# A change to a kernel

A Trainium2 kernel in raw Bass for eight cores. Each change is traced through the code before it is run; then its result is given, and at the end why.

## The inputs

From the reference program:

~~~python
D_MODEL = 1024
BATCH = 8
SEQ = 2048
DEPTH = 4
CHUNK = 64
D_MIX = D_MODEL
D_MLSTM = D_MIX // 2
D_POOL = D_MIX - D_MLSTM
N_MLSTM_HEADS = 4
HEAD_DIM = D_MLSTM // N_MLSTM_HEADS
POOL_WINDOWS = (2, 4, 8, 16)
N_POOL_GROUPS = len(POOL_WINDOWS)
POOL_GROUP_DIM = D_POOL // N_POOL_GROUPS
CONV_WIDTH = 4
D_FF = 4 * D_MODEL
OFF_Q = 0
OFF_K = OFF_Q + D_MLSTM
OFF_V = OFF_K + D_MLSTM
OFF_G = OFF_V + D_MLSTM
OFF_O = OFF_G + 2 * N_MLSTM_HEADS
OFF_P = OFF_O + D_MLSTM
D_IN = OFF_P + D_POOL
ALPHA = (2.0 * DEPTH) ** 0.25
BETA = (8.0 * DEPTH) ** -0.25
LN_EPS = 1e-5
def setup_inputs(seed: int = 0) -> dict:
    key = jax.random.key(seed)
    ks = jax.random.split(key, 16)
    L = DEPTH
    nrm = jax.random.normal
    x = nrm(ks[0], (BATCH, SEQ, D_MODEL), jnp.float32)
    w_in = nrm(ks[1], (L, D_MODEL, D_IN), jnp.float32) * D_MODEL ** -0.5
    b_i = 0.1 * nrm(ks[2], (L, N_MLSTM_HEADS), jnp.float32)
    b_f = jnp.linspace(3.0, 6.0, N_MLSTM_HEADS, dtype=jnp.float32)[None] + 0.1 * nrm(ks[3], (L, N_MLSTM_HEADS), jnp.float32)
    b_gate = jnp.concatenate([b_i, b_f], axis=-1)
    w_conv = nrm(ks[4], (L, CONV_WIDTH, 2 * D_MLSTM), jnp.float32) * CONV_WIDTH ** -0.5
    hn_g = 1.0 + 0.02 * nrm(ks[5], (L, D_MLSTM), jnp.float32)
    w_pool = nrm(ks[6], (L, N_POOL_GROUPS, POOL_GROUP_DIM, POOL_GROUP_DIM), jnp.float32) * POOL_GROUP_DIM ** -0.5
    pool_scale = 1.0 + 0.02 * nrm(ks[7], (L, D_POOL), jnp.float32)
    w_out = nrm(ks[8], (L, D_MIX, D_MODEL), jnp.float32) * (D_MIX ** -0.5) * BETA
    ln1_g = 1.0 + 0.02 * nrm(ks[9], (L, D_MODEL), jnp.float32)
    ln1_b = 0.02 * nrm(ks[10], (L, D_MODEL), jnp.float32)
    w_ff1 = nrm(ks[11], (L, D_MODEL, D_FF), jnp.float32) * D_MODEL ** -0.5
    w_ff2 = nrm(ks[12], (L, D_FF, D_MODEL), jnp.float32) * (D_FF ** -0.5) * BETA
    ln2_g = 1.0 + 0.02 * nrm(ks[13], (L, D_MODEL), jnp.float32)
    ln2_b = 0.02 * nrm(ks[14], (L, D_MODEL), jnp.float32)
    return {"x": x, "w_in": w_in, "b_gate": b_gate, "w_conv": w_conv, "hn_g": hn_g,
            "w_pool": w_pool, "pool_scale": pool_scale, "w_out": w_out,
            "ln1_g": ln1_g, "ln1_b": ln1_b, "w_ff1": w_ff1, "w_ff2": w_ff2,
            "ln2_g": ln2_g, "ln2_b": ln2_b}
~~~

## The kernel

This version passes the check below. Parts that the changes do not touch are left out, as marked.

~~~python
import math
from collections import namedtuple
from contextlib import ExitStack
import numpy as np
import concourse.bass as bass
import concourse.mybir as mybir
from concourse.bass_utils import run_bass_kernel_spmd
F32 = mybir.dt.float32
BF16 = mybir.dt.bfloat16
AF = mybir.ActivationFunctionType
ALU = mybir.AluOpType
AX = mybir.AxisListType
S = 2048
D = 1024
DIN = 2568
DFF = 4096
NSEG = 4
SEG = 512
ALPHA = (2.0 * 4) ** 0.25
LN_EPS = 1e-5
LNK = math.log(128.0 ** -0.5)
FRING = 3
MRING = 2
FBANKS = (0, 1, 2, 3, 4, 5, 6, 7)
MBANKS = (0, 1, 2, 3, 4, 5, 6, 7)
LEAD = 2.5
CALM = 1.0
LATE = 4.0
DMA_US = 7.5
DMA_LAT = 3.0
DVE_FROM = 1
ROWS_US = 7.0
GT_AT = (1, 2, 4)
X_AT = (6.0, 46.0, 56.0, 66.0)
X_STEP = 2.6
M_AT = (15.0, 20.0, 32.0, 38.0, 26.0)
Step = namedtuple("Step", "kind l s i b banks sq")
Want = namedtuple("Want", "kind l s i b")
def blocks(L):
    out = [(0, (0,)), (0, (1,)), (0, (2, 3))]
    for l in range(1, L):
        out += [(l, (0, 1)), (l, (2, 3))]
    return out
def mixer_stream(l, s):
    w = []
    def add(*kinds):
        for kind, i in kinds:
            w.append(Want(kind, l, s, i, -1))
    first = (l, s) == (0, 0)
    add(("gate", 0), ("o", 0), ("o", 1), ("o", 2), ("o", 3), ("proj", 0), ("proj", 1), ("gt0", 0))
    for t in range(8):
        if 0 < t < 7:
            add(("proj", t + 1))
        if l < DVE_FROM:
            add(("conv", t))
        else:
            add(("dconv", t), ("silu", t))
        if t in GT_AT:
            add(("gt%d" % (GT_AT.index(t) + 1), 0))
        if first and t % 2 == 0:
            add(("pool", t // 2))
        if first and t % 2 == 1:
            add(("pmap", t // 2))
    add(("ktr", 0), ("v", 0), ("s", 0))
    if not first:
        add(("pool", 0))
    for c in range(4):
        if c < 3:
            add(("ktr", c + 1), ("v", c + 1))
        add(("oo", c), ("dc", c))
        if c:
            add(("ht", c - 1))
        if c < 3:
            add(("s", c + 1))
            if not first:
                add(("pool", c + 1))
        add(("hn", c))
        if not first:
            add(("pmap", c))
    add(("outp", 0), ("outp", 1), ("outp", 2), ("ht", 3))
    add(*(("outp", c) for c in range(3, 8)))
    return w
def norm_stream(which, l, s, last):
    w = []
    for c in range(4):
        if which == 0:
            w += [Want("cast0", l, s, c, -1), Want("tr0", l, s, c, -1)]
            continue
        if c == 0:
            w.append(Want("lns%d" % which, l, s, 0, -1))
        if c < 3:
            w.append(Want("lns%d" % which, l, s, c + 1, -1))
        w.append(Want("lna%d" % which, l, s, c, -2 if last else -1))
        if not last:
            w.append(Want("tr%d" % which, l, s, c, -1))
    return w
# ... lines 97 to 111 left out
N_BANKS = {"dconv": 0, "silu": 0, "gt2": 2, "oo": 2, "dc": 2, "gt0": 0, "hn": 0, "cast0": 0, "lns1": 0, "lna1": 0, "lns2": 0, "lna2": 0}
U = 0.2157
PE_US = {"gate": 8 * U, "o": 8 * U, "pool": 8 * U, "proj": 8 * U, "v": 8 * U, "outp": 8 * U, "f1": 8 * U, "f2": 8 * U, "conv": 4 * U,
         "pmap": U, "gt1": 0.13, "gt2": 0.34, "gt3": 0.22, "ktr": 0.22, "s": 0.22, "oo": 0.45, "dc": 0.24, "ht": 0.22, "tr0": 0.45, "tr1": 0.45, "tr2": 0.45}
SEM = 0.12
def parts(x):
# ... lines 118 to 120 left out
    if k == "o":
        return [("ACT", 1.9 if i == 0 else 0.6, ["PE"], 1)]
# ... lines 123 to 134 left out
    if k == "proj" and l >= DVE_FROM:
# ... lines 136 to 141 left out
    if k == "proj":
        return [("POOL", 2.9, [("conv", l, s, i - 2, "PE")] if i >= 2 else [], 0),
# ... lines 144 to 170 left out
    if k == "cast0":
        n = s * 4 + i - 2
        return [("DVE", 1.1, [("tr0", 0, n // 4, n % 4, "PE")] if n >= 0 else [], 0)]
# ... lines 174 to 178 left out
def needs(x):
    k, l, s, i = x.kind, x.l, x.s, x.i
    if k == "gate":
        return [("tr2", l - 1, s, 3, "ACT") if l else ("tr0", 0, s, 3, "ACT")]
    if k == "gt1":
        return [("gt0", l, s, 0, "DVE")]
    if k == "gt2":
        return [("gt1", l, s, 0, "ACT")]
    if k == "gt3":
        return [("gt2", l, s, 0, "ACT")]
    if k == "pmap":
        return [("pool", l, s, i, "DVE")]
    if k == "conv":
        return [("proj", l, s, i, "ACT"), ("proj", l, s, i, "DG")]
    if k in ("ktr", "s"):
        return [("conv" if l < DVE_FROM else "silu", l, s, 7, "ACT")]
    if k == "oo":
        return [("s", l, s, i, "DVE"), ("v", l, s, i, "DVE"), ("dc", l, s, i - 1, "ACT") if i else ("gt2", l, s, 0, "ACT")]
    if k == "dc":
        return [("ktr", l, s, i, "ACT"), ("v", l, s, i, "DVE")]
    if k == "ht":
        return [("hn", l, s, i, "ACT")]
    if k == "outp":
        return [("ht", l, s, i % 4, "DVE"), ("pmap", l, s, 3, "ACT")]
    if k == "tr0":
        return [("cast0", l, s, i, "DVE")]
    if k in ("tr1", "tr2"):
        return [("lna" + k[2], l, s, i, "ACT")]
    if k == "f1":
        return [("tr1", l, s, 3, "ACT")]
    if k == "f2":
        return [("f1", l, s, (i[0], j), "SQ") for j in range(8)]
    return []
M_LAST = (("o", 3), ("proj", 3), ("proj", 7), ("pool", 3), ("v", 3), ("outp", 3), ("outp", 7))
M_FIRST = {("o", 0): 0, ("proj", 0): 1, ("proj", 4): 2, ("v", 0): 3, ("pool", 0): 4, ("outp", 0): 5, ("outp", 4): 6}
def x_at(x):
    return X_AT[x.s] + (X_STEP * x.i if x.s == 0 else 0.0)
def m_slot(i):
    if i < 5:
        return (("m", 0), ("m", 1), ("f", 0), ("f", 2), ("f", 1))[i]
    return "m", (i + 1) % MRING
def m_use(i):
    return 0 if i < 5 else (i - 5) // MRING + 1
def m_next(x):
    return "f" if (x.l, x.s) == (0, 0) and (x.kind, x.i) in (("proj", 7), ("v", 3), ("pool", 3)) else "m"
def f_last(x, segs):
    if x.s != segs[-1]:
        return False
    return (x.kind == "f1" and x.i[1] in (3, 7)) or (x.kind == "f2" and x.i[2] == 3)
def schedule(L):
    blks = blocks(L)
    norm1, norm2, mixer, mlp = [], [], [], []
    for s in range(NSEG):
        norm1 += norm_stream(0, 0, s, False)
    order = [(l, s) for l in range(L) for s in range(NSEG)]
# ... lines 234 to 236 left out
    per_seg = len(mixer) // len(order)
# ... lines 238 to 245 left out
    after = {}
# ... lines 247 to 252 left out
    free = dict.fromkeys(("PE", "ACT", "DVE", "POOL", "SP", "DMA"), 0.0)
    bank_free = [0.0] * 8
# ... lines 255 to 258 left out
    idle = 0.0
    def need_time(deps):
        t = 0.0
        for d in deps:
            if d not in end:
                return None
            t = max(t, end[d] + SEM)
        return t
    def banks_of(n, x):
        pool = FBANKS if n == "mlp" else MBANKS
        return sorted(pool, key=lambda bk: (bank_free[bk], bk))[:N_BANKS.get(x.kind, 1)]
    def start_of(n, x):
        if x.kind in PE_US:
# ... lines 272 to 288 left out
        deps = []
# ... lines 290 to 296 left out
        if t is not None and x.kind in ("lna1", "lna2") and rows not in (None, (x.kind, x.l)):
# ... lines 298 to 306 left out
        at = {n: start_of(n, x) for n, x in heads}
# ... lines 308 to 324 left out
        banks = []
# ... lines 326 to 329 left out
        if x.kind in PE_US:
# ... lines 331 to 347 left out
        for eng, us, deps, frees in parts(x):
# ... lines 349 to 377 left out
    def __init__(self, eng):
        self.eng = eng
        self.seen = {}
    def wait_ge(self, sem, value):
        if value > 0 and self.seen.get(id(sem), 0) < value:
            self.eng.wait_ge(sem, value)
            self.seen[id(sem)] = value
def build(depth=4):
    L = depth
    nc = bass.Bass("TRN2", target_bir_lowering=False)
    x_d = nc.dram_tensor("x", [S, D], F32, kind="ExternalInput").ap()
    w_in_d = nc.dram_tensor("w_in", [L, D, DIN], F32, kind="ExternalInput").ap()
    b_gate_d = nc.dram_tensor("b_gate", [L, 8], F32, kind="ExternalInput").ap()
    w_conv_d = nc.dram_tensor("w_conv", [L, 4, D], F32, kind="ExternalInput").ap()
    hn_g_d = nc.dram_tensor("hn_g", [L, 512], F32, kind="ExternalInput").ap()
    w_pool_d = nc.dram_tensor("w_pool", [L, 4, 128, 128], F32, kind="ExternalInput").ap()
    pool_scale_d = nc.dram_tensor("pool_scale", [L, 512], F32, kind="ExternalInput").ap()
    w_out_d = nc.dram_tensor("w_out", [L, D, D], F32, kind="ExternalInput").ap()
    ln_d = [nc.dram_tensor(n, [L, D], F32, kind="ExternalInput").ap() for n in ("ln1_g", "ln1_b", "ln2_g", "ln2_b")]
    w_ff1_d = nc.dram_tensor("w_ff1", [L, D, DFF], F32, kind="ExternalInput").ap()
    w_ff2_d = nc.dram_tensor("w_ff2", [L, DFF, D], F32, kind="ExternalInput").ap()
    y_d = nc.dram_tensor("y", [S, D], F32, kind="ExternalOutput").ap()
    gscr_d = nc.dram_tensor("gscr", [L, NSEG, 8, SEG], F32, kind="Internal").ap()
# ... lines 401 to 408 left out
        if st.kind in ("lna1", "lna2"):
# ... lines 410 to 419 left out
    with ExitStack() as es:
        def sb(name, shape, dt):
            return es.enter_context(nc.sbuf_tensor(name, shape, dt))
        def sem(name):
            return es.enter_context(nc.semaphore(name))
        XF = sb("XF", [128, 16, D], F32)
        XB = sb("XB", [128, 8, S], BF16)
        H = sb("H", [128, 8, 1024], BF16)
        FR = [sb(f"FR{i}", [128, 8, 512], BF16) for i in range(FRING)]
        MR = [sb(f"MR{i}", [128, 8, 512], BF16) for i in range(MRING)]
        QT = sb("QT", [128, 4, 512], BF16)
        KT = sb("KT", [128, 4, 512], BF16)
        YM = sb("YM", [128, 4, 512], BF16)
        YP = sb("YP", [128, 4, 512], BF16)
        LNG = sb("LNG", [128, D], F32)
        LNB = sb("LNB", [128, D], F32)
        XH = [sb(f"XH{i}", [128, D], BF16) for i in range(2)]
        UQ = [sb(f"UQ{i}", [128, 516], BF16) for i in range(2)]
        CA0 = sb("CA0", [128, 512], F32)
        DG = [CA0[:, 256 * i:256 * i + 256].bitcast(BF16).rearrange("p (a c) -> p a c", c=128) for i in range(2)]
        PB = [sb(f"PB{i}", [128, 528], BF16) for i in range(2)]
        WS = sb("WS", [128, 512], F32)
        G8 = WS[0:8, :]
        CA = [CA0[:, :], WS[:, :]]
        DF = [sb(f"DF{i}", [128, 512], BF16) for i in range(2)]
        KTOK = [sb(f"KTOK{i}", [128, 4, 128], BF16) for i in range(2)]
        VP = [sb(f"VP{i}", [128, 4, 129], BF16) for i in range(2)]
        AT = [sb(f"AT{i}", [128, 4, 128], BF16) for i in range(2)]
        HN = sb("HN", [128, 4, 128], BF16)
        C = sb("C", [128, 4, 129], F32)
        CB = sb("CB", [128, 4, 129], BF16)
        GI = sb("GI", [16, 128], F32)
        GF = sb("GF", [16, 128], F32)
        NA = sb("NA", [16, 128], F32)
        GM = sb("GM", [16, 4], F32)
        ROW = sb("ROW", [1, 32], F32)
        MFULL = sb("MFULL", [1, 4, 5], F32)
        MC = sb("MC", [1, 16], F32)
        TR = sb("TR", [1, 16], F32)
        SCR = sb("SCR", [1, 16], F32)
        NMC = sb("NMC", [16, 2], F32)
        SCB = sb("SCB", [128, 16], F32)
        ET = sb("ET", [128, 16], F32)
        THRT = sb("THRT", [128, 16], F32)
        BST = sb("BST", [128, 4, 6], F32)
        MV = [sb(f"MV{i}", [128, 4, 2], F32) for i in range(2)]
        DN = sb("DN", [128, 4], F32)
        DN2 = sb("DN2", [128, 4], F32)
        VE = [sb(f"VE{i}", [128, 4], F32) for i in range(2)]
        SS = [sb(f"SS{i}", [128, 4], F32) for i in range(2)]
        MN = [sb(f"MN{i}", [128, 4], F32) for i in range(2)]
        NB = [sb(f"NB{i}", [128, 4], F32) for i in range(2)]
        LST = {w: sb(f"LST{w}", [128, 2, 6], F32) for w in (1, 2)}
        LMV = {w: [sb(f"LMV{w}{i}", [128, 2], F32) for i in range(2)] for w in (1, 2)}
        LVE = {w: [sb(f"LVE{w}{i}", [128, 1], F32) for i in range(2)] for w in (1, 2)}
        LRS = {w: [sb(f"LRS{w}{i}", [128, 1], F32) for i in range(2)] for w in (1, 2)}
        HALO = sb("HALO", [128, 8, 4], BF16)
        PHALO = sb("PHALO", [128, 4, 16], BF16)
        WSC = sb("WSC", [128, 4], F32)
        CS = sb("CS", [128, 16], F32)
        IDENTB = sb("IDENTB", [128, 128], BF16)
        IDENTF = sb("IDENTF", [128, 128], F32)
        MASK = sb("MASK", [128, 128], BF16)
        ONESR = sb("ONESR", [16, 128], F32)
        NHALF = sb("NHALF", [128, 4], F32)
        INVC = sb("INVC", [128, 16], F32)
        PRM2T = sb("PRM2T", [128, 8 * L], F32)
        WCVT = sb("WCVT", [128, 32 * L], F32)
        BG = sb("BG", [8, 4], F32)
        WP = [sb(f"WP{i}", [128, 4, 128], BF16) for i in range(1)]
        GW = sb("GW", [128, 8, 8], BF16)
        PS = [es.enter_context(nc.psum_tensor(f"PS{i}", [128, 512], F32)) for i in range(8)]
        PRMS = H[:, 0, 0:512].bitcast(F32).rearrange("p (a c) -> p a c", c=128)
        ONESF = LNG[:, 0:128]
        full = [sem(f"bank_full{i}") for i in range(8)]
        f_landed = [sem(f"mlp_w_landed{i}") for i in range(FRING)]
# ... lines 496 to 506 left out
        consts_made = sem("consts_made")
        params_made = sem("params_made")
# ... lines 509 to 513 left out
        pool_dg = sem("pool_dg")
        act_ca = sem("act_ca")
        dve_cv = sem("dve_cv")
# ... lines 517 to 546 left out
        MI = {"o": 0, "q": 1, "k": 2, "v": 3, "p": 4, "wo0": 5, "wo1": 6}
        MCOL = {"q": 0, "k": 512, "v": 1024, "o": 1544, "p": 2056}
        def gate_v(l, s, k):
            return 19 * (l * 4 + s) + l + 1 + k
        def xb_in(q, l, s):
            if l == 0:
                q.wait_ge(act_xb[0], s * 4 + 4)
            else:
                q.wait_ge(act_xb[2], ((l - 1) * 4 + s) * 4 + 4)
        def done(q, kind, l, s, i):
            b, u = bank_at[(kind, l, s, i)][-1]
            q.wait_ge(full[b], u + 1)
        def uq_read(q, l, s, i):
            g = l * 4 + s
            if i < 2 and g == 0:
                return
            pl, ps_ = (l, s) if i >= 2 else prior(l, s)
            if pl < DVE_FROM:
                done(q, "conv", pl, ps_, (i - 2) % 8)
            else:
                q.wait_ge(dve_cv, 3 * ((pl * 4 + ps_) * 8 + (i - 2) % 8 - 32 * DVE_FROM) + 3)
        def prior(l, s):
            return divmod(l * 4 + s - 1, 4)
        def f_tiles():
            for l, segs in blks:
                for qq in range(4):
                    for i in range(2):
                        c0 = qq * 1024 + i * 512
                        yield w_ff1_d[l][:, c0:c0 + 512].rearrange("(k p) n -> p k n", p=128)
                    for i in range(2):
                        yield w_ff2_d[l][qq * 1024:(qq + 1) * 1024, i * 512:(i + 1) * 512].rearrange("(k p) n -> p k n", p=128)
        def m_tiles():
            for l in range(L):
                for s in range(NSEG):
                    for n in ("o", "q", "k", "v", "p"):
                        yield w_in_d[l][:, MCOL[n]:MCOL[n] + 512].rearrange("(k p) n -> p k n", p=128)
                    for i in range(2):
                        yield w_out_d[l][:, i * 512:(i + 1) * 512].rearrange("(k p) n -> p k n", p=128)
        def pool_program():
# ... lines 586 to 589 left out
            def fill_f(i):
                if i < len(ft):
                    e.dma_start(out=FR[i % FRING][:, :, :], in_=ft[i]).then_inc(f_landed[i % FRING], 16)
            def fill_m(i):
                if i < len(mt):
                    ring, j = m_slot(i)
                    if ring == "m":
                        e.dma_start(out=MR[j][:, :, :], in_=mt[i]).then_inc(m_landed[j], 16)
                    else:
                        e.dma_start(out=FR[j][:, :, :], in_=mt[i]).then_inc(f_landed[j], 16)
            def fill_gw(l):
                with nc.allow_non_contiguous_dma(reason="gate weights, 32B rows"):
                    e.dma_start(out=GW[:, :, :], in_=w_in_d[l][:, 1536:1544].rearrange("(k p) n -> p k n", p=128)).then_inc(gw_landed, 16)
            def fill_wp(l):
                e.dma_start(out=WP[0][:, :, :], in_=w_pool_d[l].rearrange("g c d -> c g d")).then_inc(wp_landed, 16)
            fill_m(0)
            fill_gw(0)
            fill_m(1)
            fill_wp(0)
            for nm in (4, 2, 3):
                fill_m(nm)
            nm = 5
            e.memset(ONESR[:], 1.0).then_inc(consts_made, 1)
            e.memset(NHALF[:], -0.5).then_inc(consts_made, 1)
            e.memset(ONESF, 1.0).then_inc(consts_made, 1)
            for t in range(16):
                e.memset(INVC[:, t:t + 1], 1.0 / (t + 1)).then_inc(consts_made, 1)
            q.wait_ge(consts_made, 3)
            for dst, op in ((IDENTF, ALU.is_equal), (IDENTB, ALU.is_equal), (MASK, ALU.is_ge)):
                e.affine_select(out=dst[:], in_=ONESF, pattern=[[1, 128]], compare_op=op, fill=0.0, base=0,
                                channel_multiplier=-1).then_inc(consts_made, 1)
            q.wait_ge(consts_made, 22)
            for kind, l, s, i, b, banks, sq in steps:
                g = l * 4 + s
                if kind == "gate":
# ... lines 625 to 631 left out
                elif kind == "proj":
                    t = i
                    n = g * 8 + t
                    uq_read(q, l, s, t)
                    q.wait_ge(params_made, 2)
                    if s == 0:
                        e.memset(UQ[t % 2][:, 0:3], 0.0).then_inc(pool_uqh, 1)
                    else:
                        q.wait_ge(pool_halo, n - 8 + 1)
                        e.tensor_copy(out=UQ[t % 2][:, 0:3], in_=HALO[:, t, 0:3]).then_inc(pool_uqh, 1)
                    if l < DVE_FROM:
                        for j in range(4):
                            c = l * 32 + j * 8 + t
                            ins = e.tensor_scalar(out=DG[t % 2][:, j, :], in0=IDENTB[:, :], scalar1=WCVT[:, c:c + 1], scalar2=None, op0=ALU.mult)
                        ins.then_inc(pool_dg, 1)
                    q.wait_ge(act_uq, n + 1)
                    q.wait_ge(pool_uqh, n + 1)
                    e.tensor_copy(out=HALO[:, t, 0:3], in_=UQ[t % 2][:, 512:515]).then_inc(pool_halo, 1)
                elif kind == "pool":
                    n = g * 4 + i
# ... lines 652 to 692 left out
        def sp_program():
            q, e = Queue(nc.sync), nc.sync
            def load_x(s):
                for c in range(4):
                    t = s * 4 + c
                    e.dma_start(out=XF[:, t, :], in_=x_d[t * 128:(t + 1) * 128, :]).then_inc(x_landed[s] if s else x0_landed[c], 16)
            def load_g(r):
                kind, l = runs[r]
                a = 0 if kind == "lna1" else 2
                e.dma_start(out=LNG[:, :], in_=ln_d[a][l:l + 1, :].to_broadcast([128, D])).then_inc(rows_landed, 16)
            def load_b(r):
                kind, l = runs[r]
                a = 1 if kind == "lna1" else 3
                e.dma_start(out=LNB[:, :], in_=ln_d[a][l:l + 1, :].to_broadcast([128, D])).then_inc(rows_landed, 16)
            load_x(0)
            for kind, l, s, i, b, banks, sq in steps:
                g = l * 4 + s
                if kind == "gate":
# ... lines 711 to 713 left out
                    if g:
                        q.wait_ge(dve_gate, gate_v(*prior(l, s), 19))
                    e.dma_start(out=GI[0:16, :], in_=gscr_d[l, s, 0:4, :].rearrange("g (c t) -> (g c) t", t=128)).then_inc(gi_landed, 16)
                    e.dma_start(out=GF[0:16, :], in_=gscr_d[l, s, 4:8, :].rearrange("g (c t) -> (g c) t", t=128)).then_inc(gf_landed, 16)
                    if g == 0:
                        for xs in range(1, NSEG):
                            load_x(xs)
                        q.wait_ge(consts_made, 22)
                        load_g(0)
                        load_b(0)
# ... lines 724 to 737 left out
        def pe_program():
            q, e = Queue(nc.tensor), nc.tensor
            emptied = {}
            def bank(bu, by, value):
                b, u = bu
                if b in emptied:
                    q.wait_ge(*emptied[b])
                emptied[b] = (by, value)
                return PS[b]
            def use_m(g, name):
                i = g * 7 + MI[name]
                ring, j = m_slot(i)
                q.wait_ge((m_landed if ring == "m" else f_landed)[j], 16 * (m_use(i) + 1))
                return (MR if ring == "m" else FR)[j]
            f_base = {}
            def use_f(b, qq, i):
                n = b * 16 + qq * 4 + i
                if n == len(blks) * 16 - 1:
                    m = L * NSEG * 7
                    q.wait_ge(m_landed[m_slot(m)[1]], 16 * (m_use(m) + 1))
                    return MR[m_slot(m)[1]]
                q.wait_ge(f_landed[n % FRING], 16 * (n // FRING + 2))
                return FR[n % FRING]
            q.wait_ge(consts_made, 22)
            for kind, l, s, i, b, banks, sq in steps:
                g = l * 4 + s
                tok = slice(s * SEG, (s + 1) * SEG)
                if kind == "gate" and g == 0:
# ... lines 766 to 768 left out
                    e.transpose(out=PS[2][:, 0:8 * L], in_=PRMS[0:8 * L, 0, :], identity=IDENTF[0:8 * L, 0:8 * L])
                    e.transpose(out=PS[2][:, 128:128 + 32 * L], in_=PRMS[0:32 * L, 1, :], identity=IDENTF[0:32 * L, 0:32 * L]).then_inc(params_made, 1)
                    emptied[2] = (params_made, 3)
                if kind == "gate":
# ... lines 773 to 778 left out
                elif kind in ("o", "pool", "proj"):
                    if kind == "o":
# ... lines 781 to 785 left out
                    else:
                        W, h = use_m(g, "q" if i < 4 else "k"), i % 4
                        if l < DVE_FROM:
                            ps = bank(banks[0], act_uq, g * 8 + i + 1)
                        else:
                            ps = bank(banks[0], act_ca, g * 8 + i + 1 - 32 * DVE_FROM)
# ... lines 792 to 816 left out
                elif kind == "conv":
# ... lines 818 to 820 left out
                    q.wait_ge(pool_dg, g * 8 + i + 1)
                    for j in range(4):
                        ins = e.matmul(ps[:, :], lhsT=DG[i % 2][:, j, :], rhs=UQ[i % 2][:, j:j + 512], start=j == 0, stop=j == 3)
# ... lines 824 to 830 left out
                elif kind == "v":
                    W = use_m(g, "v")
# ... lines 833 to 870 left out
                elif kind == "outp":
                    hf, c = divmod(i, 4)
                    W = use_m(g, "wo%d" % hf)
# ... lines 874 to 890 left out
                elif kind == "f1":
                    qq, j = i
                    W = use_f(b, qq, j // 4)
# ... lines 894 to 898 left out
                elif kind == "f2":
                    qq, hf, c = i
                    W = use_f(b, qq, 2 + hf)
# ... lines 902 to 908 left out
        def act_program():
            q, e = Queue(nc.scalar), nc.scalar
            def bank(bu):
                b, u = bu
                q.wait_ge(full[b], u + 1)
                return PS[b]
# ... lines 915 to 919 left out
            for kind, l, s, i, b, banks, sq in steps:
                g = l * 4 + s
                if kind in ("lna1", "lna2"):
                    w = int(kind[3])
                    n = g * 4 + i
                    if not (w == 2 and l == L - 1):
# ... lines 926 to 928 left out
                        else:
# ... lines 930 to 972 left out
                elif kind == "pmap":
                    c = 4 * L + l * 4 + i
                    ps = bank(banks[0])
                    q.wait_ge(params_made, 2)
                    if g:
                        done(q, "outp", *prior(l, s), 7)
                    e.activation(out=YP[:, i, :], in_=ps[:, :], func=AF.Identity, scale=PRM2T[:, c:c + 1]).then_inc(act_yp, 1)
                elif kind == "proj":
# ... lines 981 to 983 left out
                    if n >= 2:
                        q.wait_ge(pool_halo, n - 1)
                    e.activation(out=UQ[i % 2][:, 3:515], in_=ps[:, :], func=AF.Identity).then_inc(act_uq, 1)
                    if l >= DVE_FROM:
                        c = l * 32 + 24 + i
                        if l == DVE_FROM and s == 0:
                            done(q, "conv", l - 1, 3, 7)
                        q.wait_ge(act_silu, n - 1)
                        q.wait_ge(dve_df, g * 4)
                        q.wait_ge(g8_stored, 16 * (g + 1))
                        e.activation(out=CA[i % 2], in_=ps[:, :], func=AF.Identity, scale=WCVT[:, c:c + 1]).then_inc(act_ca, 1)
                elif kind == "silu":
                    n = g * 8 + i
                    done(q, "oo", *prior(l, s), 3)
                    q.wait_ge(dve_cv, 3 * (n - 32 * DVE_FROM) + 3)
# ... lines 999 to 1032 left out
                elif kind == "f1":
# ... lines 1034 to 1040 left out
                    else:
                        q.wait_ge(params_made, 1)
                    h = H[:, j, p:p + 512]
                    e.activation(out=h, in_=ps[:, :], func=AF.Relu).then_inc(act_hr, 1)
# ... lines 1045 to 1047 left out
        def dve_program():
            q, e = Queue(nc.vector), nc.vector
            def bank(bu):
                b, u = bu
                q.wait_ge(full[b], u + 1)
                return PS[b]
            q.wait_ge(consts_made, 22)
            for kind, l, s, i, b, banks, sq in steps:
                g = l * 4 + s
                if kind == "cast0":
# ... lines 1058 to 1064 left out
                    e.tensor_copy(out=XH[n % 2][:, :], in_=XF[:, n, :]).then_inc(dve_xh0, 1)
                elif kind == "gate" and s == 0:
                    if g == 0:
                        q.wait_ge(params_made, 1)
                        e.tensor_copy(out=PRM2T[:, 0:8 * L], in_=PS[2][:, 0:8 * L])
                        e.tensor_copy(out=WCVT[:, 0:32 * L], in_=PS[2][:, 128:128 + 32 * L]).then_inc(params_made, 2)
                    q.wait_ge(dve_gate, gate_v(l - 1, 3, 19) if l else 0)
                    e.memset(MFULL[0:1, :, :], 0.0).then_inc(dve_gate, 1)
                    q.wait_ge(dve_gate, gate_v(l, 0, 0))
                elif kind == "gt0":
                    q.wait_ge(act_gate, 6 * g + 3)
                    e.tensor_tensor_scan(out=NA[:, :], data0=ONESR[:, :], data1=GF[:, :], initial=0.0, op0=ALU.mult, op1=ALU.add).then_inc(dve_gate, 1)
                    q.wait_ge(gi_landed, 16 * (g + 1))
                    q.wait_ge(dve_gate, gate_v(l, s, 1))
                    e.tensor_tensor(out=GI[:, :], in0=GI[:, :], in1=NA[:, :], op=ALU.add).then_inc(dve_gate, 1)
                    q.wait_ge(dve_gate, gate_v(l, s, 2))
                    e.tensor_reduce(out=GM[:, 2:3], in_=GI[:, :], axis=AX.X, op=ALU.max).then_inc(dve_gate, 1)
                    e.tensor_scalar(out=GM[:, 0:1], in0=NA[:, 127:128], scalar1=-1.0, scalar2=None, op0=ALU.mult).then_inc(dve_gate, 1)
                    q.wait_ge(dve_gate, gate_v(l, s, 4))
                    e.tensor_tensor(out=GM[:, 1:2], in0=GM[:, 2:3], in1=GM[:, 0:1], op=ALU.add).then_inc(dve_gate, 1)
# ... lines 1085 to 1114 left out
                elif kind == "gt3":
# ... lines 1116 to 1120 left out
                    q.wait_ge(dve_gate, gate_v(l, s, 18))
                    e.tensor_tensor(out=THRT[:, :], in0=THRT[:, :], in1=THRT[:, :], op=ALU.mult).then_inc(dve_gate, 1)
                elif kind == "pool":
                    n = g * 4 + i
# ... lines 1125 to 1129 left out
                    if l >= DVE_FROM:
# ... lines 1131 to 1141 left out
                    if c0:
                        m = l * 4 + i
                        q.wait_ge(dve_first, 2 * m)
                        e.tensor_tensor(out=CS[:, 0:c0], in0=WS[:, 0:c0], in1=INVC[:, 0:c0], op=ALU.mult).then_inc(dve_first, 1)
                        q.wait_ge(dve_first, 2 * m + 1)
                        e.tensor_tensor(out=DF[i % 2][:, 0:c0], in0=CS[:, 0:c0], in1=pb[:, 16:16 + c0], op=ALU.subtract).then_inc(dve_first, 1)
                    e.scalar_tensor_tensor(out=DF[i % 2][:, c0:512], in0=WS[:, c0:512], scalar=1.0 / win, in1=pb[:, 16 + c0:528],
                                           op0=ALU.mult, op1=ALU.subtract).then_inc(dve_df, 1)
                elif kind == "dconv":
                    n = g * 8 + i
                    m = n - 32 * DVE_FROM
                    q.wait_ge(act_uq, n + 1)
                    q.wait_ge(pool_uqh, n + 1)
                    q.wait_ge(act_ca, m + 1)
                    for j in range(3):
                        c = l * 32 + j * 8 + i
                        q.wait_ge(dve_cv, 3 * m + j)
                        e.scalar_tensor_tensor(out=CA[i % 2], in0=UQ[i % 2][:, j:j + 512], scalar=WCVT[:, c:c + 1], in1=CA[i % 2],
                                               op0=ALU.mult, op1=ALU.add).then_inc(dve_cv, 1)
                elif kind == "v":
                    n = g * 4 + i
# ... lines 1163 to 1288 left out
_NAMES = ["x", "w_in", "b_gate", "w_conv", "hn_g", "w_pool", "pool_scale", "w_out",
          "ln1_g", "ln1_b", "w_ff1", "w_ff2", "ln2_g", "ln2_b"]
def kernel(**inputs):
    arrs = {k: np.ascontiguousarray(np.asarray(inputs[k], dtype=np.float32)) for k in _NAMES}
    B = arrs["x"].shape[0]
    L = arrs["w_in"].shape[0]
    nc = build(depth=L)
    in_maps = []
    for b in range(B):
        m = {k: arrs[k] for k in _NAMES if k != "x"}
        m["x"] = np.ascontiguousarray(arrs["x"][b])
        in_maps.append(m)
    res = run_bass_kernel_spmd(nc, in_maps, core_ids=list(range(B)))
    return np.stack([res.results[b]["y"] for b in range(B)], axis=0).astype(np.float32)
~~~

## The check

Each version is built for the chip and then run in the instruction-level simulator with its race detector on. The run must end, and the outputs must be finite and agree with the reference within bounds. A version can fail by a data race, a semaphore race, a deadlock, NaN or inf, wrong values, a read of memory that it has not written, or a refusal by the build. The simulator fills memory that was never written with NaN and refuses most reads of bytes that still belong to an earlier tile.

## Change 1, to the kernel above

~~~diff
--- before.py
+++ after.py
@@ -28,12 +28,13 @@
 LATE = 4.0
 DMA_US = 7.5
 DMA_LAT = 3.0
-DVE_FROM = 1
+DVE_FROM = 2
 ROWS_US = 7.0
 GT_AT = (1, 2, 4)
-X_AT = (6.0, 46.0, 56.0, 66.0)
+GT_FIRST = (3, 4, 6)
+X_AT = (6.0, 60.0, 105.0, 113.0)
 X_STEP = 2.6
-M_AT = (15.0, 20.0, 32.0, 38.0, 26.0)
+M_AT = (20.0, 26.5, 40.0, 46.5, 33.5)
 Step = namedtuple("Step", "kind l s i b banks sq")
 Want = namedtuple("Want", "kind l s i b")
 def blocks(L):
@@ -47,23 +48,25 @@
         for kind, i in kinds:
             w.append(Want(kind, l, s, i, -1))
     first = (l, s) == (0, 0)
-    add(("gate", 0), ("o", 0), ("o", 1), ("o", 2), ("o", 3), ("proj", 0), ("proj", 1), ("gt0", 0))
+    os = [("o", c) for c in range(4)]
+    add(*(os + [("gate", 0)] if first else [("gate", 0)] + os))
+    add(("proj", 0), ("proj", 1), ("gt0", 0))
     for t in range(8):
         if 0 < t < 7:
             add(("proj", t + 1))
-        if l < DVE_FROM:
+        if l * 4 + s < DVE_FROM:
             add(("conv", t))
         else:
             add(("dconv", t), ("silu", t))
-        if t in GT_AT:
-            add(("gt%d" % (GT_AT.index(t) + 1), 0))
-        if first and t % 2 == 0:
+        at = GT_FIRST if first else GT_AT
+        if t in at:
+            add(("gt%d" % (at.index(t) + 1), 0))
+        if first and t % 2 == 1:
             add(("pool", t // 2))
-        if first and t % 2 == 1:
-            add(("pmap", t // 2))
+            if t > 1:
+                add(("pmap", t // 2 - 1))
     add(("ktr", 0), ("v", 0), ("s", 0))
-    if not first:
-        add(("pool", 0))
+    add(("pmap", 3) if first else ("pool", 0))
     for c in range(4):
         if c < 3:
             add(("ktr", c + 1), ("v", c + 1))
@@ -119,7 +122,7 @@
     if k == "gate":
         return [("ACT", 0.67, ["PE"], 1), ("SP", 8.5, ["ACT"], 0)]
     if k == "o":
-        return [("ACT", 1.9 if i == 0 else 0.6, ["PE"], 1)]
+        return [("ACT", 1.9 if i == 0 else 0.6, ["PE"], 1)] + ([("POOL", 9.8, [], 0)] if (l, s, i) == (0, 0, 0) else [])
     if k == "gt0":
         return [("ACT", 1.9, [("gate", l, s, 0, "SP")], 0), ("DVE", 1.5, ["ACT"], 0)]
     if k == "gt1":
@@ -132,7 +135,7 @@
         return [("ACT", 0.6, ["PE"], 1), ("POOL", 0.6, ["ACT"], 0), ("DVE", 2.2, ["ACT"], 0)]
     if k == "pmap":
         return [("ACT", 0.7, ["PE"], 1)]
-    if k == "proj" and l >= DVE_FROM:
+    if k == "proj" and l * 4 + s >= DVE_FROM:
         last = [("dconv", l, s, i - 2, "DVE")] if i >= 2 else []
         return [("POOL", 0.4, last, 0), ("ACT", 1.35, ["PE"] + last, 1), ("POOL", 0.4, ["ACT"], 0)]
     if k == "dconv":
@@ -140,7 +143,7 @@
     if k == "silu":
         return [("ACT", 1.9 if i == 0 else 0.6, [("dconv", l, s, i, "DVE")], 0)]
     if k == "proj":
-        return [("POOL", 2.9, [("conv", l, s, i - 2, "PE")] if i >= 2 else [], 0),
+        return [("POOL", 2.9 if l * 4 + s > 1 or ((l, s) == (0, 0) and i < 4) else 0.4, [("conv", l, s, i - 2, "PE")] if i >= 2 else [], 0),
                 ("ACT", 0.6, ["PE"] + ([("conv", l, s, i - 2, "PE")] if i >= 2 else []), 1), ("POOL", 0.25, ["ACT"], 0)]
     if k == "conv":
         return [("ACT", 1.9 if i == 0 else 0.6, ["PE"], 1)]
@@ -170,7 +173,8 @@
         return [("DVE", 2.65, [(("lns" + k[3]), l, s, i, "POOL")], 0), ("ACT", 1.1, ["DVE", tr] if i else ["DVE"], 0)]
     if k == "cast0":
         n = s * 4 + i - 2
-        return [("DVE", 1.1, [("tr0", 0, n // 4, n % 4, "PE")] if n >= 0 else [], 0)]
+        deps = [("tr0", 0, n // 4, n % 4, "PE")] if n >= 0 else []
+        return [("DVE", 1.1, deps + [("tr1", 0, 0, 3, "PE")] if s > 1 else deps, 0)]
     if k in ("tr0", "tr1", "tr2"):
         return [("ACT", 1.05, ["PE"], 1)]
     if k == "f1":
@@ -189,9 +193,10 @@
     if k == "pmap":
         return [("pool", l, s, i, "DVE")]
     if k == "conv":
-        return [("proj", l, s, i, "ACT"), ("proj", l, s, i, "DG")]
+        dg = {0: ("o", 0, 0, 0, "POOL") if i < 4 else ("proj", 0, 0, i - 4, "POOL"), 1: ("proj", 0, 0, 3, "POOL")}
+        return [("proj", l, s, i, "ACT"), dg.get(l * 4 + s, ("proj", l, s, i, "DG"))]
     if k in ("ktr", "s"):
-        return [("conv" if l < DVE_FROM else "silu", l, s, 7, "ACT")]
+        return [("conv" if l * 4 + s < DVE_FROM else "silu", l, s, 7, "ACT")]
     if k == "oo":
         return [("s", l, s, i, "DVE"), ("v", l, s, i, "DVE"), ("dc", l, s, i - 1, "ACT") if i else ("gt2", l, s, 0, "ACT")]
     if k == "dc":
@@ -215,7 +220,7 @@
     return X_AT[x.s] + (X_STEP * x.i if x.s == 0 else 0.0)
 def m_slot(i):
     if i < 5:
-        return (("m", 0), ("m", 1), ("f", 0), ("f", 2), ("f", 1))[i]
+        return (("m", 0), ("m", 1), ("f", 0), ("f", 1), ("f", 2))[i]
     return "m", (i + 1) % MRING
 def m_use(i):
     return 0 if i < 5 else (i - 5) // MRING + 1
@@ -228,12 +233,15 @@
 def schedule(L):
     blks = blocks(L)
     norm1, norm2, mixer, mlp = [], [], [], []
-    for s in range(NSEG):
+    order = [(l, s) for l in range(L) for s in range(NSEG)]
+    for s in (0, 1):
         norm1 += norm_stream(0, 0, s, False)
-    order = [(l, s) for l in range(L) for s in range(NSEG)]
     for l, s in order:
         mixer += mixer_stream(l, s)
         norm1 += norm_stream(1, l, s, False)
+        if (l, s) == (0, 0):
+            for later in (2, 3):
+                norm1 += norm_stream(0, 0, later, False)
     per_seg = len(mixer) // len(order)
     share = []
     for b, (l, segs) in enumerate(blks):
@@ -251,6 +259,7 @@
     streams = {"norm2": norm2, "norm1": norm1, "mixer": mixer, "mlp": mlp}
     pos = dict.fromkeys(streams, 0)
     free = dict.fromkeys(("PE", "ACT", "DVE", "POOL", "SP", "DMA"), 0.0)
+    free["DMA"] = M_AT[3]
     bank_free = [0.0] * 8
     uses = [0] * 8
     end, steps = {}, []
@@ -546,6 +555,10 @@
         dve_ffn = sem("dve_ffn")
         MI = {"o": 0, "q": 1, "k": 2, "v": 3, "p": 4, "wo0": 5, "wo1": 6}
         MCOL = {"q": 0, "k": 512, "v": 1024, "o": 1544, "p": 2056}
+        def dg_of(g, t):
+            return H[:, t, SEG:2 * SEG].rearrange("p (a c) -> p a c", c=128) if g < 2 else DG[t % 2]
+        def dg_made(g, t):
+            return (t + 1, 8)[g] if g < 2 else (g - 1) * 8 + t + 1
         def gate_v(l, s, k):
             return 19 * (l * 4 + s) + l + 1 + k
         def xb_in(q, l, s):
@@ -561,10 +574,10 @@
             if i < 2 and g == 0:
                 return
             pl, ps_ = (l, s) if i >= 2 else prior(l, s)
-            if pl < DVE_FROM:
+            if pl * 4 + ps_ < DVE_FROM:
                 done(q, "conv", pl, ps_, (i - 2) % 8)
             else:
-                q.wait_ge(dve_cv, 3 * ((pl * 4 + ps_) * 8 + (i - 2) % 8 - 32 * DVE_FROM) + 3)
+                q.wait_ge(dve_cv, 3 * ((pl * 4 + ps_) * 8 + (i - 2) % 8 - 8 * DVE_FROM) + 3)
         def prior(l, s):
             return divmod(l * 4 + s - 1, 4)
         def f_tiles():
@@ -602,13 +615,13 @@
                     e.dma_start(out=GW[:, :, :], in_=w_in_d[l][:, 1536:1544].rearrange("(k p) n -> p k n", p=128)).then_inc(gw_landed, 16)
             def fill_wp(l):
                 e.dma_start(out=WP[0][:, :, :], in_=w_pool_d[l].rearrange("g c d -> c g d")).then_inc(wp_landed, 16)
+            def make_dg(g, t):
+                for j in range(4):
+                    c = (g // 4) * 32 + j * 8 + t
+                    ins = e.tensor_scalar(out=dg_of(g, t)[:, j, :], in0=IDENTB[:, :], scalar1=WCVT[:, c:c + 1], scalar2=None, op0=ALU.mult)
+                ins.then_inc(pool_dg, 1)
             fill_m(0)
             fill_gw(0)
-            fill_m(1)
-            fill_wp(0)
-            for nm in (4, 2, 3):
-                fill_m(nm)
-            nm = 5
             e.memset(ONESR[:], 1.0).then_inc(consts_made, 1)
             e.memset(NHALF[:], -0.5).then_inc(consts_made, 1)
             e.memset(ONESF, 1.0).then_inc(consts_made, 1)
@@ -619,9 +632,18 @@
                 e.affine_select(out=dst[:], in_=ONESF, pattern=[[1, 128]], compare_op=op, fill=0.0, base=0,
                                 channel_multiplier=-1).then_inc(consts_made, 1)
             q.wait_ge(consts_made, 22)
+            fill_m(1)
+            fill_wp(0)
+            for nm in (4, 2, 3):
+                fill_m(nm)
+            nm = 5
             for kind, l, s, i, b, banks, sq in steps:
                 g = l * 4 + s
-                if kind == "gate":
+                if (kind, g, i) == ("o", 0, 0):
+                    q.wait_ge(params_made, 3)
+                    for t in range(4):
+                        make_dg(0, t)
+                elif kind == "gate":
                     if s == NSEG - 1 and l + 1 < L:
                         done(q, "gate", l, s, 0)
                         fill_gw(l + 1)
@@ -639,11 +661,10 @@
                     else:
                         q.wait_ge(pool_halo, n - 8 + 1)
                         e.tensor_copy(out=UQ[t % 2][:, 0:3], in_=HALO[:, t, 0:3]).then_inc(pool_uqh, 1)
-                    if l < DVE_FROM:
-                        for j in range(4):
-                            c = l * 32 + j * 8 + t
-                            ins = e.tensor_scalar(out=DG[t % 2][:, j, :], in0=IDENTB[:, :], scalar1=WCVT[:, c:c + 1], scalar2=None, op0=ALU.mult)
-                        ins.then_inc(pool_dg, 1)
+                    if g == 0 and t < 4:
+                        make_dg(0, t + 4)
+                    elif 1 < g < DVE_FROM:
+                        make_dg(g, t)
                     q.wait_ge(act_uq, n + 1)
                     q.wait_ge(pool_uqh, n + 1)
                     e.tensor_copy(out=HALO[:, t, 0:3], in_=UQ[t % 2][:, 512:515]).then_inc(pool_halo, 1)
@@ -715,12 +736,16 @@
                         q.wait_ge(dve_gate, gate_v(*prior(l, s), 19))
                     e.dma_start(out=GI[0:16, :], in_=gscr_d[l, s, 0:4, :].rearrange("g (c t) -> (g c) t", t=128)).then_inc(gi_landed, 16)
                     e.dma_start(out=GF[0:16, :], in_=gscr_d[l, s, 4:8, :].rearrange("g (c t) -> (g c) t", t=128)).then_inc(gf_landed, 16)
-                    if g == 0:
-                        for xs in range(1, NSEG):
-                            load_x(xs)
-                        q.wait_ge(consts_made, 22)
-                        load_g(0)
-                        load_b(0)
+                elif (kind, g, i) == ("v", 0, 0):
+                    q.wait_ge(f_landed[m_slot(3)[1]], 16)
+                    load_x(1)
+                    q.wait_ge(consts_made, 22)
+                    load_g(0)
+                    load_b(0)
+                elif (kind, g, i) == ("outp", 0, 0):
+                    done(q, "v", 0, 0, 3)
+                    load_x(2)
+                    load_x(3)
                 elif kind in ("lna1", "lna2"):
                     w = int(kind[3])
                     n = g * 4 + i
@@ -762,7 +787,7 @@
             for kind, l, s, i, b, banks, sq in steps:
                 g = l * 4 + s
                 tok = slice(s * SEG, (s + 1) * SEG)
-                if kind == "gate" and g == 0:
+                if kind == "o" and g == 0 and i == 0:
                     q.wait_ge(prm_landed, 16 * 4)
                     if 2 in emptied:
                         q.wait_ge(*emptied[2])
@@ -785,10 +810,10 @@
                         ps = bank(banks[0], act_pb, g * 4 + i + 1)
                     else:
                         W, h = use_m(g, "q" if i < 4 else "k"), i % 4
-                        if l < DVE_FROM:
+                        if l * 4 + s < DVE_FROM:
                             ps = bank(banks[0], act_uq, g * 8 + i + 1)
                         else:
-                            ps = bank(banks[0], act_ca, g * 8 + i + 1 - 32 * DVE_FROM)
+                            ps = bank(banks[0], act_ca, g * 8 + i + 1 - 8 * DVE_FROM)
                     for k in range(8):
                         ins = e.matmul(ps[:, :], lhsT=W[:, k, h * 128:(h + 1) * 128], rhs=XB[:, k, tok], start=k == 0, stop=k == 7)
                     ins.then_inc(full[banks[0][0]], 1)
@@ -818,9 +843,9 @@
                     ps = bank(banks[0], act_silu, g * 8 + i + 1)
                     q.wait_ge(pool_uqh, g * 8 + i + 1)
                     q.wait_ge(act_uq, g * 8 + i + 1)
-                    q.wait_ge(pool_dg, g * 8 + i + 1)
+                    q.wait_ge(pool_dg, dg_made(g, i))
                     for j in range(4):
-                        ins = e.matmul(ps[:, :], lhsT=DG[i % 2][:, j, :], rhs=UQ[i % 2][:, j:j + 512], start=j == 0, stop=j == 3)
+                        ins = e.matmul(ps[:, :], lhsT=dg_of(g, i)[:, j, :], rhs=UQ[i % 2][:, j:j + 512], start=j == 0, stop=j == 3)
                     ins.then_inc(full[banks[0][0]], 1)
                 elif kind == "ktr":
                     ps = bank(banks[0], act_ktok, g * 4 + i + 1)[:, 0:256].bitcast(BF16)
@@ -926,7 +951,9 @@
                         if n:
                             pl, ps_ = divmod((n - 1) // 4, 4)
                             done(q, "tr%d" % w, pl, ps_, (n - 1) % 4)
-                        else:
+                        if n == 0:
+                            done(q, "tr0", 0, 1 if w == 1 else 3, 3)
+                        elif n == 4 and w == 1:
                             done(q, "tr0", 0, 3, 3)
                         q.wait_ge(dve_ap[w], 2 * n + 2)
                         e.activation(out=XH[w - 1][:, :], in_=XF[:, s * 4 + i, :], func=AF.Identity).then_inc(act_xh[w], 1)
@@ -984,10 +1011,10 @@
                     if n >= 2:
                         q.wait_ge(pool_halo, n - 1)
                     e.activation(out=UQ[i % 2][:, 3:515], in_=ps[:, :], func=AF.Identity).then_inc(act_uq, 1)
-                    if l >= DVE_FROM:
+                    if l * 4 + s >= DVE_FROM:
                         c = l * 32 + 24 + i
-                        if l == DVE_FROM and s == 0:
-                            done(q, "conv", l - 1, 3, 7)
+                        if g == DVE_FROM:
+                            done(q, "conv", *prior(l, s), 7)
                         q.wait_ge(act_silu, n - 1)
                         q.wait_ge(dve_df, g * 4)
                         q.wait_ge(g8_stored, 16 * (g + 1))
@@ -995,7 +1022,7 @@
                 elif kind == "silu":
                     n = g * 8 + i
                     done(q, "oo", *prior(l, s), 3)
-                    q.wait_ge(dve_cv, 3 * (n - 32 * DVE_FROM) + 3)
+                    q.wait_ge(dve_cv, 3 * (n - 8 * DVE_FROM) + 3)
                     dst = QT if i < 4 else KT
                     e.activation(out=dst[:, i % 4, :], in_=CA[i % 2], func=AF.Silu).then_inc(act_silu, 1)
                 elif kind == "conv":
@@ -1040,6 +1067,8 @@
                         done(q, "f2", blks[b - 1][0], blks[b - 1][1][-1], (3, 1, 3))
                     else:
                         q.wait_ge(params_made, 1)
+                    if p:
+                        done(q, "conv", 0, 1, 7)
                     h = H[:, j, p:p + 512]
                     e.activation(out=h, in_=ps[:, :], func=AF.Relu).then_inc(act_hr, 1)
                     if sq == "ACT":
@@ -1051,7 +1080,6 @@
                 b, u = bu
                 q.wait_ge(full[b], u + 1)
                 return PS[b]
-            q.wait_ge(consts_made, 22)
             for kind, l, s, i, b, banks, sq in steps:
                 g = l * 4 + s
                 if kind == "cast0":
@@ -1062,12 +1090,15 @@
                         q.wait_ge(x0_landed[i], 16)
                     if n >= 2:
                         done(q, "tr0", 0, (n - 2) // 4, (n - 2) % 4)
+                    if s > 1:
+                        done(q, "tr1", 0, 0, 3)
                     e.tensor_copy(out=XH[n % 2][:, :], in_=XF[:, n, :]).then_inc(dve_xh0, 1)
-                elif kind == "gate" and s == 0:
-                    if g == 0:
+                elif (kind, g, i) == ("o", 0, 0):
+                        q.wait_ge(consts_made, 22)
                         q.wait_ge(params_made, 1)
                         e.tensor_copy(out=PRM2T[:, 0:8 * L], in_=PS[2][:, 0:8 * L])
                         e.tensor_copy(out=WCVT[:, 0:32 * L], in_=PS[2][:, 128:128 + 32 * L]).then_inc(params_made, 2)
+                elif kind == "gate" and s == 0:
                     q.wait_ge(dve_gate, gate_v(l - 1, 3, 19) if l else 0)
                     e.memset(MFULL[0:1, :, :], 0.0).then_inc(dve_gate, 1)
                     q.wait_ge(dve_gate, gate_v(l, 0, 0))
@@ -1127,7 +1158,7 @@
                     q.wait_ge(act_pb, n + 1)
                     q.wait_ge(pool_pbh, n + 1)
                     q.wait_ge(g8_stored, 16 * (g + 1))
-                    if l >= DVE_FROM:
+                    if l * 4 + s >= DVE_FROM:
                         q.wait_ge(act_silu, g * 8 + 8)
                     q.wait_ge(dve_df, n)
                     q.wait_ge(dve_ws, 2 * n)
@@ -1149,7 +1180,7 @@
                                            op0=ALU.mult, op1=ALU.subtract).then_inc(dve_df, 1)
                 elif kind == "dconv":
                     n = g * 8 + i
-                    m = n - 32 * DVE_FROM
+                    m = n - 8 * DVE_FROM
                     q.wait_ge(act_uq, n + 1)
                     q.wait_ge(pool_uqh, n + 1)
                     q.wait_ge(act_ca, m + 1)
~~~

### Trace

1. The hunks, in order.
- Constants: `DVE_FROM` 1→2, now compared with `l * 4 + s`; `GT_FIRST`; `X_AT` and `M_AT`.
- `mixer_stream`: for the first segment the o steps precede gate, pool moves to odd t, and pmap trails.
- `parts`, `needs`, `schedule`: cost-model edges. cast0/tr0 of segments 2 and 3 follow norm1 of (0,0).
- `m_slot`: tile 3 goes from FR2 to FR1, tile 4 from FR1 to FR2.
- `dg_of`/`dg_made`: the diagonals of g=0,1 live in the upper half of H; semaphore `pool_dg`.
- Pool: `make_dg`, and fills 1, wp, 4, 2, 3 issued after the constants.
- SP: x loads move to the v and outp steps.
- PE: the parameter transposes move to ("o",0,0); bank counters and lhsT change.
- ACT: XH waits, CA offset, f1 wait.
- DVE: the constants wait and the parameter copies move to ("o",0,0); cast0 wait; offsets.

2. Are the diagonals written before they are read? `make_dg(0, t)` runs for t=0..3 at ("o",0,0) after `q.wait_ge(params_made, 3)`, and for t=4..7 in proj 0..3. Each increments `pool_dg` by 1, so it ends at 8. Conv reads at `dg_made(0,t)` = t+1: 1 for t=0, 5 for t=4, 8 for t=7. For g=1 it is 8. With `DVE_FROM` 2, `1 < g < DVE_FROM` is never true, so nothing goes past 8. The operand is `H[:, t, 512:1024]`, 512 bf16, viewed as 4×128: SBUF, legal for GpSimd and PE. PRMS uses `H[:, 0, 0:512]`, so it is disjoint.

3. Can f1 overwrite the diagonals? For p≠0 ACT does `done(q, "conv", 0, 1, 7)`. PE matmuls complete in program order, as the Trainium skill's TensorE page states, so all 16 conv reads have ended by then. With p=0 the upper half is untouched. This closes on that wait.

4. Parameters. PE waits `prm_landed`, transposes into PS[2] and raises `params_made` to 1; DVE waits 1, copies, and adds 2 for a total of 3. Pool waits 3. `emptied[2] = (params_made, 3)` guards the bank. DVE now takes `consts_made` 22 at this step; cast0 before it reads only XF, and the later consumers follow in queue order. Closed.

5. CA and UQ offsets. First segment on DVE: g=2, n=16, m=0; `act_ca` 1, `dve_cv` 3. Last: n=127, m=111, `dve_cv` 336. `uq_read` for g=2, i=0 takes prior (0,1), which is 1 < 2, hence conv 6; for g=3 it takes 3*(16+6-16... with prior g=2, (2*8+6-16)=6, giving 21, the third update of m=6. CA reuse waits `act_silu` n-1, so tile n-2 is done. All agree.

6. XH. lna1 n=0 writes XH[0] after tr0(1,3); cast0 s>1 writes after tr1(0,0,3); lna1 n=4 waits tr0(3,3); lna2 n=0 waits tr0(3,3). Each reuse has its wait. Whether lna2(0,0) can sit ahead of the tr0 steps of segment 3 depends on `schedule`, which is partly left out.

7. SP. `load_x(1)` is at the v step, with cast0 of segment 1 aimed at 60 us. SP's v-step wait is on a Pool fill. `load_x(2)` and `load_x(3)` wait v 3, which precedes outp in the mixer. `load_g` overwrites ONESF only after `consts_made` 22. No printed cycle appears.

8. Now the weight slots. Tiles are o=0, q=1, k=2, v=3, p=4. After the change `return (("m", 0), ("m", 1), ("f", 0), ("f", 1), ("f", 2))[i]` puts k in FR0, v in FR1, p in FR2. The MLP tiles go by `FR[i % FRING]`: tile 0 to FR0, tile 1 to FR1, tile 2 to FR2. They may enter only as the borrowed slots are freed; `m_next` returns "f" for ("proj",7), ("v",3), ("pool",3) of the first segment. In what order do these three come?

9. Old stream: t=6 adds proj 7, then pool 3 in the same trip; v comes after the loop. Order proj 7, pool 3, v 3, freeing FR0 (k), FR1 (p), FR2 (v), exactly the order of MLP tiles 0, 1, 2. New stream: t=6 adds proj 7; t=7 is odd and adds `("pool", 7 // 2)` = pool 3; then `ktr 0, v 0, s 0, pmap 3`, and v 3 in trip c=2. The order is again proj 7, pool 3, v 3. But the slots freed are now FR0 (k), FR2 (p), FR1 (v).

10. Does the refill follow the slot or a counter? The calls in `pool_program` are partly left out. `fill_f(i)` takes its slot from `i % FRING`, and `m_next` yields only a ring name, not a slot; the M ring visibly uses a counter, `nm = 5`. With a counter for the F ring likewise, the second release issues `fill_f(1)`, `FR[1]`, once pool 3 is done. FR1 then still holds the v weights, and v 0 to v 3 have not run.

11. Consequence of that reading. PE's v does `use_m(g, "v")`: `f_landed[1]` ≥ 16*(0+1) = 16, met by tile 3's own landing. It then reads FR1 while the DMA of MLP tile 1 writes it. Nothing orders the two: Pool waited only for pool 3 (tile in FR2). Even the two DMA writes to FR1 are unordered, since Pool never waits for tile 3 to land, and the Trainium skill's DMA page says two DMAs on one queue are not ordered. FR2's refill after v 3 is harmless, as p is finished. The same pair of DMAs also shares `f_landed[1]`, so the wait for 16 could mix increments; that page warns of exactly this.

12. Could the unseen lines save it? Only if the refill after pool 3 selected slot 2, or waited for v 3. Nothing printed selects a slot that way; the old mapping was matched precisely to release order, which suggests a sequential refill.

13. Weighing. Diagonals, parameters, XH and CA close on printed waits. The `m_slot` swap breaks the match between release order and ring order: the MLP tile 1 write into FR1 meets the v weights. The forecast is a data race on FR1, with a semaphore race on `f_landed[1]` as the next candidate; the residual doubt is the left-out refill code.

Verdict before the run: it fails with a data race (chance of passing: 27 in 100).

### Result

The version read memory that it had not written, or went out of bounds.

~~~text
RuntimeError: Attempt to read data for sbuf tensor XB (id: 7) accessed memory that's partially uninitialized
~~~

## Trying a fix

The message says only that a read of XB (id 7) met bytes not yet written; it names no instruction. XB gets the transposed input from the `tr0` steps, whose ACT copies `xb_in` counts. The change puts the four o steps before gate in the first segment. `needs` ties `tr0` 3 only to "gate" and returns nothing for "o", and the PE wait `xb_in` likely sits in the left-out gate lines. So the first o matmul reads `XB[:, k, tok]` unguarded. The repair supplies the schedule dependency and the wait `act_xb[0]` at 4, at the first o. It waits after the parameter transposes, which need no XB. Steps 8 to 10 of the trace point to another moved order: releases are k, p, v, while `m_slot` now gives FR0, FR2, FR1. A sequential refill likely follows, so that line returns.

~~~diff
--- before.py
+++ after.py
@@ -183,5 +183,5 @@
 def needs(x):
     k, l, s, i = x.kind, x.l, x.s, x.i
-    if k == "gate":
+    if k == "gate" or (k, l, s) == ("o", 0, 0):
         return [("tr2", l - 1, s, 3, "ACT") if l else ("tr0", 0, s, 3, "ACT")]
     if k == "gt1":
@@ -221,5 +221,5 @@
 def m_slot(i):
     if i < 5:
-        return (("m", 0), ("m", 1), ("f", 0), ("f", 1), ("f", 2))[i]
+        return (("m", 0), ("m", 1), ("f", 0), ("f", 2), ("f", 1))[i]
     return "m", (i + 1) % MRING
 def m_use(i):
@@ -795,4 +795,5 @@
                     e.transpose(out=PS[2][:, 128:128 + 32 * L], in_=PRMS[0:32 * L, 1, :], identity=IDENTF[0:32 * L, 0:32 * L]).then_inc(params_made, 1)
                     emptied[2] = (params_made, 3)
+                    xb_in(q, l, s)
                 if kind == "gate":
                     ps = bank(banks[0], act_gate, 6 * g + 1)
~~~

The wait holds PE until all four ACT copies of segment 0 have reached XB, and the new dependency puts those `tr0` steps ahead of o, so the wait closes no cycle. The slot line restores a mapping whose release order is unchanged, and SP's wait follows it through `m_slot(3)`. Remaining risk lies in left-out waits that relied on gate coming before o, or in another race that the first error hid. A pass is more likely than not. Chance of passing: 72 in 100.

The patched version passed the check.

The pass confirms that the wait and the `needs` edge together end the unwritten read; the version was not run on a chip. The patch cures the fault and keeps o ahead of gate. It gives up the change's slot swap. The text before the patch calls this another moved order, but by step 9 the release order did not move; only the mapping in `m_slot` changed. That gate's branch holds `xb_in` and that the refill is sequential were guesses at left-out lines. The `m_slot` hunk was not run alone, so it is not proven necessary.

## Why change 1 failed

PE takes its steps in order. Before the change gate stood first in each segment's stream, so a wait for XB at gate, likely in its left-out branch, also covered the o steps behind it. Moved ahead of gate, o kept neither that cover nor a schedule edge.

The rule that decides the case is that engines run independently and only semaphores order them, which the Trainium skill's architecture page states. A run on a chip could go wrong too: nothing holds the matmul back until XB is written, so it may take whatever bytes lie there.

The trace in hindsight. No later step tested the move that step 1 recorded: "for the first segment the o steps precede gate". Step 4 followed the parameter transposes to ("o",0,0) and never asked who wrote XB before the o matmuls beside them. The printed `needs` has no case for "o", so the missing schedule edge was visible.

Steps 10 to 13 ranked a race on FR1 first by guessing a refill by counter in code not printed. The release orders in step 9 recount correctly, and the patched version restores v to FR2 and p to FR1, so it lacks that mismatch. No run shows that the swap alone would race. Step 13 should have weighed the missing schedule edge, which the printed `needs` shows; whether o had a wait of its own lay in left-out lines. Its verdict was right that the version fails and wrong about how: the run stopped on a read of unwritten XB, not on a reported race.

Step 5's text breaks off in "3*(16+6-16..."; its result 21 is right.

To carry over. When a change moves steps ahead of the step that alone carried a wait and a schedule edge for a shared input, check that the new first reader has both of its own: here `xb_in` and a case in `needs`.
